# A change to a kernel

A Trainium2 kernel in Tile. Each change is traced through the code before it is run; then its result is given, and at the end why.

## The inputs

From the reference program:

~~~python
D_MODEL = 1024
BATCH = 1
SEQ = 256
DEPTH = 2
CONV_W = D_MODEL // 4
CONV_WIDTH = 31
DIFF_HEADS = 4
DIFF_HD = D_MODEL // 16
DIFF_VD = 2 * DIFF_HD
DN_HEADS = 4
DN_HD = D_MODEL // 16
DN_CONV = 5
DN_CHUNK = 64
Q_BLOCK = 128
ROPE_THETA = 10000.0
MIX_WIDTH = CONV_W + DIFF_HEADS * DIFF_VD + DN_HEADS * DN_HD
D_FF = 11 * D_MODEL // 4
N_EXPERTS = 8
TOP_K = 2
D_FF_EXPERT = 7 * D_MODEL // 2
N_DENSE = (DEPTH + 1) // 2
N_MOE = DEPTH // 2
DEEPNORM_ALPHA = (2 * DEPTH) ** 0.25
DEEPNORM_BETA = (8 * DEPTH) ** -0.25
LN_EPS = 1e-5
PROJ_SIZES = (2 * CONV_W,
              DIFF_HEADS * 2 * DIFF_HD,
              DIFF_HEADS * 2 * DIFF_HD,
              DIFF_HEADS * DIFF_VD,
              3 * DN_HEADS * DN_HD,
              DN_HEADS * DN_HD,
              2 * DN_HEADS,
              2 * DN_HEADS)
PROJ_DIM = sum(PROJ_SIZES)
DEPTH_2 = 1
GRID_W = 64
N_HEADS = 8
N_KV_HEADS = 2
HEAD_DIM = 64
GQA_GROUP = N_HEADS // N_KV_HEADS
LRU_BLOCKS = 8
LRU_C = 8.0
def setup_inputs(seed=0):
    out = dict(first_inputs(seed))
    for name, value in second_inputs(seed + 1).items():
        if name != "x":
            out[name + "_2"] = value
    return out
def setup_inputs(seed=0):
    import zlib
    import numpy as np
    out = dict(_drawn_inputs(seed))
    spreads = {}
    factors = {'conv_dw_b': 2.954,
     'conv_ln_g': 5.244,
     'conv_ln_b': 4.141,
     'diff_subln_g': 4.656,
     'dn_norm_g': 8.0,
     'norm1_g_2': 3.325,
     'q_norm_g_2': 25.804,
     'k_norm_g_2': 29.026,
     'ba_f_2': 64.0,
     'bx_f_2': 33.913,
     'ba_b_2': 64.0,
     'bx_b_2': 46.804,
     'norm2_g_2': 14.404,
     'up_conv_b_2': 29.499,
     'final_g_2': 7.941,
     'lru_conv_b_2': 7.78}
    for name, (base, spread) in spreads.items():
        noise = np.random.default_rng([zlib.crc32(name.encode()), seed]).standard_normal(out[name].shape)
        drawn = base * np.exp(spread * noise) if base else spread * noise
        out[name] = __import__('jax').numpy.asarray(drawn.astype(out[name].dtype))
    for name, factor in factors.items():
        out[name] = (out[name] * factor).astype(out[name].dtype)
    return out
~~~

## The kernel

This version passes the check below. Parts that the changes do not touch are left out, as marked.

~~~python
import math
from contextlib import ExitStack, nullcontext
import numpy as np
import concourse.bass as bass
import concourse.tile as tile
from concourse import mybir
from concourse._compat import with_exitstack
F32 = mybir.dt.float32
F32R = mybir.dt.float32r
I32 = mybir.dt.int32
AF = mybir.ActivationFunctionType
OP = mybir.AluOpType
AX = mybir.AxisListType
PSUM = bass.MemoryType.PSUM
S = 256
D = 1024
P = 128
# ... lines 18 to 28 left out
WIDE = 192
MORE = 3
KT = D // P
ALPHA = 4.0 ** 0.25
LN_EPS = 1e-5
UNIT = 4 * 272
CONST_COLS = {}
def constants():
# ... lines 37 to 39 left out
    same = half[:, None] == half[None, :]
    m = np.arange(64)
    out = []
    def put(name, a):
# ... lines 44 to 84 left out
class K:
    def __init__(self, tc, ctx, a):
        self.tc, self.ctx, self.a = tc, ctx, a
        self.nc = tc.nc
        self.V, self.A, self.G, self.T = self.nc.vector, self.nc.scalar, self.nc.gpsimd, self.nc.tensor
        self.const = self.pool("const", 1)
        self.wp = self.pool("wp", 1)
        self.xp = self.pool("xp", 1)
        self.ps = ctx.enter_context(tc.tile_pool(name="ps", bufs=1, space=PSUM))
        self.n = 0
        self.chunk = 0
        self.raws = [(self.wp, 3)]
# ... lines 97 to 104 left out
    def pool(self, name, bufs):
        return self.ctx.enter_context(self.tc.tile_pool(name=name, bufs=bufs))
# ... lines 107 to 111 left out
    def c(self, name, pat=None, **kw):
        o, n = CONST_COLS[name]
        a, b, t = [x for x in self.cst if x[0] <= o < x[1]][-1]
        ap = t[:, o - a:o - a + n]
        return ap.rearrange(pat, **kw) if pat else ap
    def bank(self, tag="mm", bufs=None):
        self.n += 1
        bufs = bufs or 4
        return self.ps.tile([P, 512], F32, tag=tag, name=f"{tag}{self.n}", bufs=bufs)
    def load(self, ap, n=4096):
        src = self.raws[self.chunk % len(self.raws)]
        self.chunk += 1
        raw = src[0].tile([P, 4096], F32, tag="raw", name=f"raw{self.chunk}", bufs=src[1]) if isinstance(src, tuple) else src
        self.nc.sync.dma_start(raw[:, :n], ap)
        return raw
    def split(self, src, shape, H=None, L=None, eng=None):
        self.n += 1
        hold = None
        if H is None:
            a, b = shape
            if self.hold:
                eng, hold = self.hold.pop(0)
            H = self.wp.tile([P, UNIT], F32R, tag="wH", name=f"wH{self.n}", bufs=4)[:, :a * b].rearrange(
                "p (a b) -> p a b", a=a)
            L = self.wp.tile([P, UNIT], F32R, tag="wL", name=f"wL{self.n}", bufs=4)[:, :a * b].rearrange(
                "p (a b) -> p a b", a=a)
        self.A.copy(H, src)
        with self.tc.issue_after(hold.ins) if hold else nullcontext():
            (eng or self.V).tensor_tensor(L, src, H.bitcast(F32), OP.subtract)
        return H, L
    def mm3(self, out, lh, ll, rh, rl, start, stop):
        self.T.matmul(out, lhsT=lh, rhs=rh, start=start, stop=False)
        self.T.matmul(out, lhsT=lh, rhs=rl, start=False, stop=False)
        return self.T.matmul(out, lhsT=ll, rhs=rh, start=False, stop=stop)
    def transpose(self, out, in_):
        n = in_.shape[0]
        self.tlast = self.T.transpose(out, in_, self.c("ident")[:n, :n])
    def rsqrt(self, out, src, scale, eps):
        self.V.tensor_scalar(out, src, scale, eps, op0=OP.mult, op1=OP.add)
        n = out.shape[1]
        return self.G.tensor_tensor(out, out, self.half_neg.to_broadcast([P, n]), OP.pow)
    def to_T(self, xn, HT, LT, width=D, t=None, tag="mm"):
# ... lines 154 to 157 left out
        else:
            for k in range(0, width // P, m):
# ... lines 160 to 165 left out
                last = self.V.tensor_tensor(LT[o], v, HT[o].bitcast(F32), OP.subtract)
# ... lines 167 to 170 left out
    def load_x(self, xT, xH, xL):
        for i in range(2):
            ks = slice(i * 4, i * 4 + 4)
# ... lines 174 to 180 left out
    def copy(self, name, out, in_):
        e = self.step(name)
        (e.copy if e is self.A else e.tensor_copy)(out, in_)
    def scale(self, name, out, in_, by):
        e = self.step(name)
        e.mul(out, in_, by) if e is self.A else e.tensor_scalar(out, in_, by, None, op0=OP.mult)
    def proj_T2(self, b, src, xH, xL, pat=None):
        for j in range(2):
            H, L = self.split(src[:, :, j * P:j * P + P], (KT, P), eng=self.unit_eng(pat))
            for k in range(KT):
                last = self.mm3(b[:, j * 256:j * 256 + 256], H[:, k], L[:, k], xH[:, k, :], xL[:, k, :], k == 0,
                                k == KT - 1)
        return last
    def proj_nat(self, outs, src, m, xH, xL, k0=0, first=0, last=KT - 1, pat=None):
        n, N = src.shape[1:]
        for j0 in range(0, n, m):
            H, L = self.split(src[:, j0:j0 + m], (m, N), eng=self.unit_eng(pat))
# ... lines 198 to 202 left out
    def layer_norm(self, r, t, g, b, add=None):
        V = self.V
# ... lines 205 to 227 left out
    def rms(self, xn, t, g, dst, add=None):
# ... lines 229 to 241 left out
    def warm(self, n, after=None):
        b = self.bank()
        z = self.zero[:, None, :].to_broadcast([P, 4, P])
        with self.tc.issue_after(after.ins) if after else nullcontext():
            for i in range(n):
                last = self.T.matmul(b.rearrange("p (a b) -> p a b", a=4), lhsT=self.zero, rhs=z, start=i == 0, stop=i == n - 1)
        return last
    def finish(self, xn, p, mm, HT, LT, after=None):
# ... lines 250 to 259 left out
        V = self.V
        ax, ex, z2 = (self.sm(list(x.shape), tag + c, 1) for c in "abc")
        V.scalar_tensor_tensor(ax, x, -1.0, x, op0=OP.mult, op1=OP.max)
        self.A.activation(ex, ax, AF.Exp, scale=-1.0)
        V.tensor_scalar(ax, ex, 2.0, None, op0=OP.add)
# ... lines 265 to 270 left out
        V.scalar_tensor_tensor(out, out, 1.0, ex, op0=OP.add, op1=OP.mult)
        V.tensor_scalar(ax, x, 0.0, None, op0=OP.max)
        V.scalar_tensor_tensor(out, out, 2.0, ax, op0=OP.mult, op1=OP.add)
    def sm(self, shape, tag, bufs=4):
        self.n += 1
        return self.mp.tile(shape, F32, tag="sm_" + tag, name=f"sm_{tag}{self.n}", bufs=bufs)
    def wk(self, cols, tag, bufs):
        self.n += 1
        return self.mp.tile([P, cols], F32, tag=tag, name=f"{tag}{self.n}", bufs=bufs)
    def mixer(self, layer, xn, xH, xL, after):
        V, A, G, T, a = self.V, self.A, self.G, self.T, self.a
# ... lines 282 to 284 left out
        def part(o, cols):
            r = self.load(w_in[P * o:P * (o + KT * cols)].rearrange("(p n) -> p n", p=P), KT * cols)
            return r[:, 0:KT * cols].rearrange("p (k f) -> p k f", k=KT)
# ... lines 288 to 324 left out
        held = None
# ... lines 326 to 335 left out
        acc = [[self.bank("acc") for n in range(2)] for t in range(2)]
# ... lines 337 to 342 left out
        after = after()
# ... lines 344 to 358 left out
    def gates(self, rows, shared):
        V, A, G, T = self.V, self.A, self.G, self.T
# ... lines 361 to 376 left out
        V.tensor_scalar(beta, beth, 1.0, 0.5, op0=OP.add, op1=OP.mult)
        V.tensor_scalar(beth, beta, 0.5, None, op0=OP.mult)
# ... lines 379 to 381 left out
        shared.update(beta=beta, beth=beth, g=g, mb=mb, E=E)
# ... lines 383 to 406 left out
    def deltanet(self, kz, qv, pp, rows, yH, yL, shared):
        V, A, G, T = self.V, self.A, self.G, self.T
# ... lines 409 to 447 left out
        def chunks(w, dst, m):
            bs = [self.bank("acc"), self.bank("acc")]
            for e in range(2):
                r = slice(e * 64, e * 64 + 64)
                for t in range(2):
                    for hp in range(2):
                        for h2 in range(2):
                            cs = slice(t * P + h2 * 64, t * P + h2 * 64 + 64)
                            o = (t * 2 + hp) * 64
                            T.matmul(bs[e][h2 * 64:h2 * 64 + 64, o:o + 64], lhsT=kT[r, hp, cs], rhs=w[r, hp, cs],
                                     start=True, stop=True)
            for e in range(2):
                ev = lambda ap: ap.rearrange("p (d r e m) -> p d r e m", d=2, e=2, m=64)[:, :, :, e]
                kv = bs[e][:, None, 0:256].rearrange("p o (r m) -> p o r m", m=64).to_broadcast([P, 2, 4, 64])
                V.tensor_tensor(ev(dst), kv, ev(m), OP.mult)
# ... lines 463 to 547 left out
        for r in range(8):
            for q in range(4):
                up = q % 2 == 0
                s = r if up else 8 + r
                src = qs[q + 1] if up else qs[q - 1]
# ... lines 553 to 592 left out
        V.tensor_scalar(eG8, eG, 0.125, None, op0=OP.mult)
# ... lines 594 to 618 left out
        for d in range(2):
# ... lines 620 to 623 left out
            for h2 in range(2):
                src = b[hv[h2]].rearrange("p (t n) -> p t n", t=2)
# ... lines 626 to 629 left out
        for h2 in range(2):
            hs = hv[h2]
# ... lines 632 to 644 left out
        for st in range(4):
# ... lines 646 to 659 left out
            if st < 3:
                Sn = self.wk(256, "S", 2).rearrange("p (d e n) -> p d e n", d=2, e=2)
                for d, (t, h2, hs) in enumerate(where):
                    if st:
                        V.tensor_tensor(Sn[:, d], St[:, d], dS[:, h2, d, t, :, None].to_broadcast([P, 2, 64]), OP.mult)
                    for h in range(4):
                        T.matmul(xb[h2][hv[h % 2], 128 + (h // 2) * 64:192 + (h // 2) * 64], lhsT=kd[hs, d * 8 + t * 4 + h],
                                 rhs=vnew[hs, h // 2, h % 2], start=True, stop=True)
# ... lines 668 to 672 left out
            for d, (t, h2, hs) in enumerate(where):
                for h in range(4):
                    e, c = h % 2, (t * 2 + h // 2) * 64
                    if st:
                        T.matmul(o[e][hs, c:c + 64], lhsT=qdT[hv[e], d, t, h // 2, hs], rhs=St[hv[e], d, h // 2],
                                 start=False, stop=st == 3 and e != h2 and h >= 2)
                    c += 256 * (e != h2)
                    T.matmul(o[h2][hs, c:c + 64], lhsT=QK[hs, d * 8 + t * 4 + h], rhs=vnew[hs, h // 2, e],
# ... lines 681 to 688 left out
        for h2 in range(2):
            self.copy("oc", o4[hv[h2], ::1 - 2 * h2], b4(h2, o[h2]))
# ... lines 691 to 705 left out
    def conv_branch(self, raw, xH, xL, pp, yH, yL, layer):
        V, A, G, T = self.V, self.A, self.G, self.T
        cb = []
        raw = raw()
        for u in range(2):
            b = self.bank()
            self.proj_T2(b, raw[:, :, u * 256:u * 256 + 256], xH, xL, pat=PATS[layer][4])
            cb.append(b.rearrange("p (j s) -> p j s", j=2))
# ... lines 714 to 721 left out
        A.activation(th, cb[1], AF.Tanh, scale=0.5)
# ... lines 723 to 725 left out
        acc = cv()
        yield
        prod = self.wk(1024, "t32", 1).rearrange("p (k s) -> p k s", k=4)
        for j in range(2):
            tw = w[:, j * 31:j * 31 + 31]
            A.activation(acc[:, j], cp[:, j, 15:271], AF.Identity, scale=tw[:, 15:16], bias=wb[:, j:j + 1])
# ... lines 732 to 735 left out
            else:
                for k0, n in ((0, 4), (4, 4), (8, 4), (12, 3), (16, 4), (20, 4), (24, 4), (28, 3)):
                    win = cp[:, j, k0:k0 + 256]
                    win = bass.AP(tensor=win.tensor, offset=win.offset, ap=[win.ap[0], [1, n], [1, 256]])
# ... lines 740 to 759 left out
        for t in range(2):
            ts = slice(t * P, (t + 1) * P)
# ... lines 762 to 765 left out
        for j in range(2):
            A.activation(th[:, j], acc[:, j], AF.Tanh, scale=hg[:, j:j + 1], bias=hg[:, 2 + j:3 + j])
            A.activation(u[:, j], acc[:, j], AF.Identity, scale=g[:, j:j + 1], bias=lb[:, j:j + 1])
        V.scalar_tensor_tensor(u, th, 1.0, u, op0=OP.add, op1=OP.mult)
# ... lines 770 to 773 left out
        self.split(v, None, yH[:, 0:2], yL[:, 0:2])
    def diff_attention(self, raws, xH, xL, rows, lambda_init, yH, yL, layer):
        V, A, G, T = self.V, self.A, self.G, self.T
# ... lines 777 to 782 left out
        V.reduce_sum(l2, pr, axis=AX.X)
# ... lines 784 to 787 left out
        for i in range(2):
            bs = [self.bank(), self.bank()]
            self.proj_nat(bs, raws(i), 2, xH, xL, pat=PATS[layer][1 + i])
            dst = self.wk(1024, "aT", 2).rearrange("p (h s) -> p h s", h=4)
            for t in range(2):
# ... lines 793 to 802 left out
                self.copy(f"rot{i}", dst[:, :, t * P:(t + 1) * P], b.rearrange("p (h s) -> p h s", h=4))
            qkT.append(dst)
# ... lines 805 to 807 left out
        self.proj_nat(bs, raws(2), 2, xH, xL, pat=PATS[layer][3])
        v = self.wk(1024, "av", 1).rearrange("p (t n) -> p t n", t=2)
        for t in range(2):
            self.copy("vv", v[:, t], bs[t])
        yield
        for t in range(2):
            for hp in range(2):
                if t + hp:
                    yield last
                hs = slice(2 * hp, 2 * hp + 2)
# ... lines 818 to 828 left out
                for h in range(2):
                    for m in range(2):
                        A.activation(pt[:, m, h], sh[m][:, h], AF.Exp, bias=mx[:, m, h:h + 1], scale=0.125,
# ... lines 832 to 841 left out
                self.copy("pT", pT, sh[0])
                for h in range(2):
                    for k in range(2):
                        last = T.matmul(ob[:, h * P:(h + 1) * P], lhsT=pT[:, h, k * P:(k + 1) * P],
# ... lines 846 to 852 left out
                for h in range(2):
                    ds = slice(h * P, (h + 1) * P)
                    V.scalar_tensor_tensor(yd[:, ds], ob[:, ds], rs[:, h:h + 1], gs, op0=OP.mult, op1=OP.mult)
                    self.transpose(sb[0][:, ds], yd[:, ds])
                o = (slice(None), slice(4 + 2 * hp, 6 + 2 * hp), slice(t * P, (t + 1) * P))
                self.split(sb[0][:, 0:256].rearrange("p (k s) -> p k s", k=2), None, yH[o], yL[o])
        yield last
    def ffn_wide(self, xH, xL, chunks, post, after):
        acc = [[self.bank("acc") for n in range(2)] for t in range(2)]
        total = sum(c[0] for c in chunks) // 2
        units, pend = [], []
        def down(items, after=None):
            HL = [(i, j, hH, hL, self.split(src[:, j:j + 1], (1, D))) for hH, hL, src, i in items for j in range(2)]
            for t in range(2):
                ts = slice(t * P, (t + 1) * P)
                for n in range(2):
                    for i, j, hH, hL, (H, L) in HL:
                        ns = slice(n * 512, n * 512 + 512)
                        mm = self.mm3(acc[t][n], hH[:, j, ts], hL[:, j, ts], H[:, 0, ns], L[:, 0, ns],
                                 i == 0 and j == 0, i == total - 1 and j == 1)
                if after:
                    after(t, acc[t], mm)
        f0 = 0
        for nf, pa, pb, pd in chunks:
            cols = nf * P
            ra, rb, rd = (self.load(p, KT * cols) for p in (pa, pb, pd))
            ra, rb = (r[:, :KT * cols].rearrange("p (k f) -> p k f", k=KT) for r in (ra, rb))
            rd = rd[:, :KT * cols].rearrange("p (f d) -> p f d", d=D)
            for u in range(nf // 2):
                banks = []
                for r in (ra, rb):
                    b = self.bank()
                    self.proj_T2(b, r[:, :, u * 256:u * 256 + 256], xH, xL)
                    banks.append(b)
                h = post(banks[0], banks[1], f0 + 2 * u)
                self.n += 1
                hH = self.mp.tile([P, 2, S], F32R, tag="hH", name=f"hH{self.n}", bufs=2)
                hL = self.mp.tile([P, 2, S], F32R, tag="hL", name=f"hL{self.n}", bufs=2)
                self.split(h, None, hH, hL)
                units.append((hH, hL, rd[:, 2 * u:2 * u + 2], len(units)))
                if 1 < len(units) < total:
                    down(units[-2:-1])
            f0 += nf
        down(units[-2:], after)
    def swiglu(self, ba, bb, f):
        s = self.wk(512, "ff", 3)
        self.A.activation(s, ba, AF.Silu)
        self.V.tensor_tensor(s, s, bb, OP.mult)
        return s.rearrange("p (j s) -> p j s", j=2)
    def logits(self, t, xH, xL):
# ... lines 903 to 905 left out
        ts = slice(t * P, (t + 1) * P)
        for k in range(KT):
            self.T.matmul(bv, lhsT=xH[:, k, ts], rhs=self.rr[:, k], start=k == 0, stop=False)
            last = self.T.matmul(bv, lhsT=xL[:, k, ts], rhs=self.rr[:, k], start=False, stop=k == KT - 1)
        if t == 1 and WARM[2]:
            self.warm(WARM[2], last)
    def route(self):
        V, A, G, T, a = self.V, self.A, self.G, self.T, self.a
# ... lines 914 to 920 left out
        self.consts(self.mp, CONST_COLS["split2"], CONSTS.shape[1])
# ... lines 922 to 928 left out
        A.copy(lg, bv[:, :, 0:8])
# ... lines 930 to 933 left out
        def pick(dst, src, mx):
            V.reduce_max(mx, src, axis=AX.X)
            V.tensor_tensor(eq, src, bc(mx), OP.is_equal)
# ... lines 937 to 940 left out
            V.scalar_tensor_tensor(dst, dst, 0.0, eq, op0=OP.is_equal, op1=OP.mult)
# ... lines 942 to 947 left out
        V.tensor_scalar(g1, e2, 1.0, None, op0=OP.add)
        V.reciprocal(g1, g1)
        V.tensor_tensor(e2, e2, g1, OP.mult)
        V.tensor_tensor(comb, sel1, bc(g1), OP.mult)
        V.tensor_tensor(l2, sel, bc(e2), OP.mult)
        V.tensor_tensor(comb, comb, l2, OP.add)
        V.tensor_tensor(sel, sel, sel1, OP.add)
        V.tensor_copy(zs[:, 1], sel[:, 0])
        V.tensor_tensor(zs[:, 2], sel[:, 0], sel[:, 1], OP.add)
        b = self.bank()
        T.matmul(b[:, 0:24], lhsT=self.c("before"), rhs=selz, start=True, stop=False)
        T.matmul(b[:, 0:24], lhsT=self.c("ones"), rhs=zs, start=False, stop=True)
        place = s8("place")
        V.scalar_tensor_tensor(place, b[:, 0:16].rearrange("p (t e) -> p t e", t=2), 1.0, sel, op0=OP.add, op1=OP.mult)
        V.tensor_scalar(place, place, -1.0, None, op0=OP.add)
        cnt = take([P, 8])
        V.tensor_copy(cnt, b[:, 16:24])
        c7 = cnt[:, 1:8]
        ahead, tie = take([P, 7, 7]), take([P, 7, 7])
        ca, cb = c7[:, None, :].to_broadcast([P, 7, 7]), c7[:, :, None].to_broadcast([P, 7, 7])
        V.tensor_tensor(ahead, ca, cb, OP.is_gt)
        V.tensor_tensor(tie, ca, cb, OP.is_equal)
        V.tensor_tensor(tie, tie, self.c("low8", "p (e f) -> p e f", e=8)[:, 0:7, 0:7], OP.mult)
        V.tensor_tensor(ahead, ahead, tie, OP.add)
        rank = take([P, 7])
        V.reduce_sum(rank, ahead, axis=AX.X)
        io = self.c("iota")
        R = ahead
        V.tensor_tensor(R, rank[:, None, :].to_broadcast([P, 7, 7]), io[:, 0:7, None].to_broadcast([P, 7, 7]), OP.is_equal)
        def by_rank(dst, src, n):
            for i in range(n):
                V.tensor_tensor(tie, R, src(i)[:, None, :].to_broadcast([P, 7, 7]), OP.mult)
                V.reduce_sum(dst(i), tie, axis=AX.X)
        ids, ns = take([P, 7]), take([P, 7])
        by_rank(lambda i: ids, lambda i: io[:, 1:8], 1)
        idi = self.xp.tile([P, 8], I32, name="idi")
        V.tensor_copy(idi[:, 0:7], ids)
        pl, cm = self.xp.tile([P, 2, 8], F32, name="pl"), s8("cm")
        V.tensor_copy(pl[:, :, 0:1], place[:, :, 0:1])
        V.tensor_copy(cm[:, :, 0:1], comb[:, :, 0:1])
        by_rank(lambda i: pl[:, i, 1:8], lambda i: place[:, i, 1:8], 2)
        by_rank(lambda i: cm[:, i, 1:8], lambda i: comb[:, i, 1:8], 2)
# ... lines 990 to 1037 stand in the diff
                self.transpose(b[:, t * P:(t + 1) * P], oh[:, t, sl].bitcast(F32))
            for t in range(2):
                T.matmul(b[:, 256:258], lhsT=oh[:, t, sl], rhs=cmp_[:, t, r], start=t == 0, stop=t == 1)
            o = self.mp.tile([P, S], F32R, tag="ohT", name=f"ohT{self.n}", bufs=2)
            V.tensor_copy(o, b[:, 0:S])
            ohT.append(o)
            gc = self.sm([P, 2], "gc")
            V.tensor_copy(gc, b[:, 256:258])
            V.tensor_tensor(gc[:, 0:1], gc[:, 0:1], gc[:, 1:2], OP.add)
            gcs.append(gc)
        yield
        for i, (gc, acc) in enumerate(zip(gcs, accs())):
            h = tile(D, "rscr" if i else "yH")
            h = [h[:, ns] for ns in half]
            l = [self.wk(512, "ff", 3).bitcast(F32R) for n in half] if i else [tile(D, "yL")]
            l = l if i else [l[0][:, ns] for ns in half]
            for n in range(2):
                A.activation(h[n], acc[n], AF.Copy, scale=gc[:, 0:1])
                V.scalar_tensor_tensor(l[n], acc[n], gc[:, 0:1], h[n].bitcast(F32), op0=OP.mult, op1=OP.subtract)
            ys.append((h, l))
        yield
        for t in range(2):
            for n in range(2):
                b = self.bank()
                for i in range(len(slots)):
                    for j, y in enumerate(ys[i]):
# ... lines 1064 to 1153 stand in the diff
        self.raws, self.chunk = [(self.wp, 3)] * 3 + [(self.mp, MORE)] * MORE, 0
        xnH = self.mp.tile([P, 2, D], F32R, tag="xnH", name="xnH")
        xnL = self.mp.tile([P, 2, D], F32R, tag="xnL", name="xnL")
        with self.tc.issue_after(self.last.ins):
# ... lines 1158 to 1184 stand in the diff
        mm = self.warm(WARM[3]) if WARM[3] else None
        for t in range(2):
            self.layer_norm(xn, t, g, b)
        for t in range(2):
            p, *_ = self.rms(xn, t, g2, h)
        xH, xL = self.xT_tiles("b2")
        self.finish(h, p, mm, xH, xL)
        return xH, xL, ahead
    def block2_loads(self, n0, n1):
        parts = {"l": [(0, 512)], "q": [(512, 512), (1024, 256)], "y": [(1280, 512)]}
        order = sorted(parts, key=ORDER2.index)
        raws = []
        for g in order:
            for o, n in parts[g]:
                if n0 <= len(raws) < n1:
                    r = self.load(self.a["w_in2"][P * KT * o:P * KT * (o + n)].rearrange("(p n) -> p n", p=P), KT * n)
                    raws.append((g, r[:, 0:KT * n].rearrange("p (k f) -> p k f", k=KT)))
                else:
                    raws.append((g, None))
        return [r for r in raws if r[1] is not None]
    def block2_in(self, xn, xH, xL, ahead):
        V, A, G, T, a = self.V, self.A, self.G, self.T, self.a
        lp = self.mp.tile([P, 44], F32, tag="lp", name="lp")
        A.dma_start(lp, a["lru_p"])
        gr = self.mp.tile([P, 128], F32, tag="gr", name="gr")
        A.dma_start(gr, a["qk_g"].partition_broadcast(P))
        self.consts(self.mp, CONST_COLS["split"], CONST_COLS["split2"])
        lw = self.mp.tile([P, 16, P], F32, tag="lw", name="lw")
        A.dma_start(lw, a["lru_w"])
        yH, yL = self.xT_tiles("b2y")
        left = self.block2_loads(3, 4)
        raws = lambda g: [r for n, r in ahead + left if n == g]
        gy = self.wk(1024, "gy", 1).rearrange("p (j s) -> p j s", j=4)
        gens = {
            "y": self.lru_gate(raws("y")[0], xH, xL, gy),
            "l": self.lru(raws("l")[0], xH, xL, yH, yL, lp, lw, gy),
            "q": self.gqa(*raws("q"), xH, xL, yH, yL, gr),
        }
        for g in ORDER2:
            next(gens[g], None)
        for g in gens:
            assert next(gens[g], 0) == 0, g
        acc = [[self.bank("acc") for n in range(2)] for t in range(2)]
        wos = [self.load(a["w_out2"][n])[:, :4096].rearrange("p (k f) -> p k f", k=KT) for n in range(2)]
# ... lines 1229 to 1231 left out
        HL = [(n, k, self.split(wos[n][:, k:k + 2], (2, 512))) for n in range(2) for k in (0, 2)]
        h = self.wk(2048, "h2", 1).rearrange("p (t d) -> p t d", t=2)
        g, rms = self.row(a["rows2"][1]), []
        for t in range(2):
            ts = slice(t * P, (t + 1) * P)
            for n, k, (H, L) in HL:
                for j in range(2):
                    mm = self.mm3(acc[t][n], yH[:, k + j, ts], yL[:, k + j, ts], H[:, j], L[:, j], False, k + j == 3)
            rms.append(self.rms(xn, t, g, h, lambda n, r: V.tensor_tensor(r, r, acc[t][n], OP.add)))
            p = next(rms[t])
        for r in rms:
            list(r)
        self.finish(h, p, mm, yH, yL)
        return h, yH, yL
    def block2(self, xn, xH, xL, ahead):
        V, A, G, T, a = self.V, self.A, self.G, self.T, self.a
        h, xH, xL = self.block2_in(xn, xH, xL, ahead)
        up = self.mp.tile([P, 48 * 4], F32, tag="upp", name="upp")
        A.dma_start(up, a["up_p"])
        cw = up[:, 0:144].rearrange("p (f k) -> p f k", k=3)
        def post(bg, bv, f):
            outs = []
            for b, f0 in ((bg, f), (bv, f + 24)):
                s = self.wk(1024, "l4", 8)[:, 0:512]
                for j in range(2):
                    d, sr, fj = s[:, j * 256:j * 256 + 256], b[:, j * 256:j * 256 + 256], f0 + j
                    A.activation(d, sr, AF.Identity, scale=cw[:, fj, 1:2], bias=up[:, 144 + fj:145 + fj])
                    V.scalar_tensor_tensor(d[:, 1:], sr[:, :-1], cw[:, fj, 0:1], d[:, 1:], op0=OP.mult, op1=OP.add)
                    V.scalar_tensor_tensor(d[:, :-1], sr[:, 1:], cw[:, fj, 2:3], d[:, :-1], op0=OP.mult, op1=OP.add)
                outs.append(s)
# ... lines 1262 to 1266 left out
        def after(t, acc, mm):
            rms.append(self.rms(xn, t, g, h, lambda n, r: V.tensor_tensor(r, r, acc[n], OP.add)))
            next(rms[t])
# ... lines 1270 to 1280 left out
    def lru(self, rx, xH, xL, yH, yL, lp, lw, gy):
        V, A, G, T, a = self.V, self.A, self.G, self.T, self.a
        cw, cb, gb, lam = lp[:, 0:16], lp[:, 16:20], lp[:, 20:36], lp[:, 36:44]
        t4 = lambda tag="l4", bufs=8: self.wk(1024, tag, bufs).rearrange("p (j s) -> p j s", j=4)
        xc = t4("xc", 1)
        for u in range(2):
            b = self.bank("acc")
            self.proj_T2(b, rx[:, :, u * 256:u * 256 + 256], xH, xL, pat=PATS2[1])
            for j in range(2):
                jj, src = 2 * u + j, b[:, j * 256:j * 256 + 256]
                d = xc[:, jj]
                w = lambda i: cw[:, jj * 4 + i:jj * 4 + i + 1]
                A.activation(d, src, AF.Identity, scale=w(2), bias=cb[:, jj:jj + 1])
                for i in (0, 1, 3):
                    off = i - 2
                    lo, hi = max(0, -off), S - max(0, off)
                    V.scalar_tensor_tensor(d[:, lo:hi], src[:, lo + off:hi + off], w(i), d[:, lo:hi], op0=OP.mult, op1=OP.add)
# ... lines 1298 to 1301 left out
        V.tensor_scalar(gh, gb, 0.5, None, op0=OP.mult)
# ... lines 1303 to 1307 left out
        for d in range(2):
            for g in range(2):
                for u in range(2):
                    b = self.bank("acc")
                    for j in range(2):
                        i = (d * 2 + g) * 4 + 2 * u + j
                        T.matmul(b[:, j * 256:j * 256 + 256], lhsT=lw[:, i], rhs=xc[:, 2 * u + j], start=True, stop=True)
                        A.activation(ri[d][g][:, 2 * u + j], b[:, j * 256:j * 256 + 256], AF.Tanh, bias=gh[:, i:i + 1], scale=0.5)
            for j in range(4):
                s = sc[:, 0, d * 4 + j:d * 4 + j + 1]
                A.activation(ths[d][:, j], ri[d][0][:, j], AF.Tanh, scale=s, bias=s)
            for j in range(4):
                ae, s = ri[d][0][:, j], sc[:, 1, d * 4 + j:d * 4 + j + 1]
                A.activation(ae, ae, AF.Exp, scale=s, bias=s)
# ... lines 1322 to 1324 left out
        hs = []
        for d in range(2):
# ... lines 1327 to 1330 left out
            st = 0 if d == 0 else S - 1
# ... lines 1332 to 1334 left out
            for j in range(4):
                rv = slice(None) if d == 0 else slice(None, None, -1)
                V.tensor_tensor_scan(th[:, j, rv], ae[:, j, rv], sq[:, j, rv], 0.0, OP.mult, OP.add)
            hs.append(th)
            yield
        V.tensor_tensor(hs[0], hs[0], hs[1], OP.add)
        V.scalar_tensor_tensor(hs[0], hs[0], 0.5, gy, op0=OP.mult, op1=OP.mult)
        self.split(hs[0], None, yH[:, 4:8], yL[:, 4:8])
    def gqa(self, rq, rkv, xH, xL, yH, yL, gr):
        V, A, G, T, a = self.V, self.A, self.G, self.T, self.a
        tabs = []
        for i in range(2):
# ... lines 1347 to 1353 left out
            tabs.append((cg, sg))
        def normed(b, t, n, tab):
# ... lines 1356 to 1366 left out
            for x in range(2):
                xs = slice(x * 32, x * 32 + 32)
# ... lines 1369 to 1380 left out
        for t in range(2):
# ... lines 1382 to 1385 left out
            A.copy(qT[:, :, t * P:(t + 1) * P], b.rearrange("p (j s) -> p j s", j=4))
# ... lines 1387 to 1389 left out
        for t in range(2):
            A.copy(v[:, t], bs[t][:, 128:256])
# ... lines 1392 to 1394 left out
            A.copy(kT[:, t * P:(t + 1) * P], b[:, 0:P])
        for t in range(2):
            for jp in range(2):
# ... lines 1398 to 1410 left out
                for e in range(2):
                    for i in range(2):
                        A.activation(pt[:, e, i], s4[e][:, i], AF.Exp, bias=mx[:, e, i:i + 1], scale=0.125,
                                     accum_out=sm[:, e, i:i + 1])
                for e in range(2):
                    for i in range(2):
                        for k in range(2):
                            ks = slice(k * P, k * P + P)
                            self.transpose(s4[e][:, i, ks], pt[:, e, i, ks])
                    (V.tensor_copy, A.copy)[e](pT[:, e], s4[e])
# ... lines 1421 to 1433 left out
                o = (slice(None), slice(jp, 4, 2), slice(t * P, (t + 1) * P))
                self.split(yt, None, yH[o], yL[o])
@with_exitstack
def forward(ctx, tc, a):
# ... lines 1438 to 1440 left out
    xn = k.xp.tile([P, 2, D], F32, name="xn")
    lnr = a["ln"]
    for layer in range(2):
        with tc.tile_pool(name=f"mix{layer}", bufs=1, reuse_waits="tile") as k.mp:
            xH, xL = k.mixer(layer, xn, xH, xL, lambda: k.after_mixer(layer, xn))
        with tc.tile_pool(name=f"ffn{layer}", bufs=1, reuse_waits="tile") as k.mp:
            if layer == 0:
                f, chunks, o = a["ffn"], [], 0
                for nf in (4, 4, 4, 4, 4, 2):
                    n = P * nf * D
                    chunks.append([nf] + [f[o + j * n:o + j * n + n].rearrange("(p n) -> p n", p=P) for j in range(3)])
# ... lines 1452 to 1454 left out
                def after(t, acc, mm):
                    p = k.add_norm(xn, t, acc, g, b)
                    if t == 1:
                        k.finish(xn, p, mm, nH, nL)
                k.ffn_wide(xH, xL, chunks, k.swiglu, after)
                xH, xL = nH, nL
            else:
                xH, xL, ahead = k.moe(xn)
    with tc.tile_pool(name="b2", bufs=1, reuse_waits="tile") as k.mp:
        k.block2(xn, xH, xL, ahead)
def tiles(w, cols, groups=None):
    k, n = w.shape
    w = w.reshape(k // P, P, n).transpose(1, 0, 2)
    return [np.ascontiguousarray(w[:, :, o:o + m]).reshape(-1) for o, m in cols]
# ... lines 1469 to 1471 left out
def pack(i):
    f = {k: np.asarray(v) for k, v in i.items()}
    out = {"cst": CONSTS}
    x = f["x"][0]
    out["xT"] = np.ascontiguousarray(x.T.reshape(KT, P, S).transpose(1, 0, 2))
    out["xn"] = np.ascontiguousarray(x.reshape(2, P, D).transpose(1, 0, 2))
    w_in, mp, mr, wo = [], [], [], []
    for l in range(2):
        w = f["w_in"][l]
        c, q, k, v, dn, z, ba = (slice(a, b) for a, b in
# ... lines 1482 to 1484 left out
        w_in.append(np.concatenate(tiles(w2, [(512, 256), (0, 512), (768, 272)] + [(1040 + 512 * j, 512) for j in range(4)])))
        mp.append(np.concatenate([a.reshape(P, -1) for a in (
            chan(f["conv_dw"][l]), chan(f["conv_dw_b"][l]), chan(f["conv_ln_g"][l]), chan(f["conv_ln_b"][l]),
            chan(f["dn_conv"][l]), f["conv_pw"][l].reshape(2, P, 256).transpose(1, 0, 2))], 1))
        mr.append(np.concatenate([f["dn_norm_g"][l], f["dn_a_log"][l].ravel(), f["dn_dt_bias"][l].ravel(),
# ... lines 1490 to 1492 left out
        wo.append(np.stack([t.reshape(P, 4096) for t in tiles(o, [(0, 512), (512, 512)])]))
    out["w_in"], out["mix_p"], out["mix_r"], out["w_o"] = (np.ascontiguousarray(np.stack(a)) for a in (w_in, mp, mr, wo))
    out["ln"] = np.ascontiguousarray(np.stack([f["ln1_g"], f["ln1_b"], f["ln2_g"], f["ln2_b"]], 1))
    def gated(wa, wb, wd, nfs):
        parts, o = [], 0
        for nf in nfs:
            n = nf * P
            parts += tiles(wa[:, o:o + n], [(0, n)]) + tiles(wb[:, o:o + n], [(0, n)])
            parts.append(np.ascontiguousarray(wd[o:o + n].reshape(nf, P, D).transpose(1, 0, 2)).reshape(-1))
            o += n
        return np.concatenate(parts)
    out["ffn"] = gated(f["ffn_w1"][0], f["ffn_w3"][0], f["ffn_w2"][0], (4, 4, 4, 4, 4, 2))
    out["router"] = np.ascontiguousarray(f["router_w"][0].reshape(KT, P, 8).transpose(1, 0, 2))
# ... lines 1506 to 1543 left out
~~~

## The check

Each version is built for the chip and then run in the instruction-level simulator with its race detector on. The run must end, and the outputs must be finite and agree with the reference within bounds. A version can fail by a data race, a semaphore race, a deadlock, NaN or inf, wrong values, a read of memory that it has not written, or a refusal by the build. The simulator fills memory that was never written with NaN and refuses most reads of bytes that still belong to an earlier tile. Tile gives a tile its slot at its first write; tiles of one tag take their slots in the order in which the code first writes them, while other ready work may be reordered; a deadlock over slots is found when the kernel is built.

## Change 1, to the kernel above

~~~diff
--- before.py
+++ after.py
@@ -990,48 +990,51 @@
         by_rank(lambda i: ns, lambda i: c7, 1)
         V.tensor_tensor(ns[:, 1:2], ns[:, 1:2], cnt[:, 0:1], OP.max)
         V.scalar_tensor_tensor(ns[:, 1:2], ns[:, 0:1], P - WIDE, ns[:, 1:2], op0=OP.add, op1=OP.max)
+        V.scalar_tensor_tensor(ns[:, 1:2], ns[:, 3:4], 64.0, ns[:, 1:2], op0=OP.add, op1=OP.max)
         V.tensor_copy(idi[:, 7:8], ns[:, 1:2])
         cmp_ = self.xp.tile([P, 2, 8, 2], F32R, name="combp")
         A.copy(cmp_[:, :, :, 0], cm)
         V.tensor_tensor(cmp_[:, :, :, 1], cm, cmp_[:, :, :, 0].bitcast(F32), OP.subtract)
         return pl, cmp_, idi
-    def gather(self, xnH, xnL, pl, cols, wide=False, into=None):
+    def gather(self, xnH, xnL, pl, parts, into=None):
         V, A, T = self.V, self.A, self.T
-        w = [P, WIDE - P, WIDE - P] if wide else [S // len(cols)] * len(cols)
         if into is None:
             self.n += 1
             into = [self.mp.tile([P, 2, S], F32R, tag="oh", name=f"oh{self.n}", bufs=2), *self.xT_tiles(f"g{self.n}")]
         oh, gH, gL = into
         for t in range(2):
-            for i, (r, slot0) in enumerate(cols):
-                last = V.tensor_scalar(oh[:, t, sum(w[:i]):sum(w[:i + 1])], self.c("iota")[:, 0:w[i]], float(slot0),
-                                       pl[:, t, r:r + 1], op0=OP.add, op1=OP.is_equal)
-        if not wide and cols[0] == (0, 0):
+            for over, r, slot0 in parts:
+                for o in ((P, P + 64) if over else (0,)):
+                    last = V.tensor_scalar(oh[:, t, o:o + (64 if over else P)], self.c("iota")[:, 0:64 if over else P],
+                                           float(slot0), pl[:, t, r:r + 1], op0=OP.add, op1=OP.is_equal)
+        if parts[0] == (False, 0, 0):
             self.hold = [(self.V, last)] * HOLD0
-        for k in range(0, KT, 2):
+        c0 = P if parts[0][0] else 0
+        w = P * (not parts[0][0]) + 64 * parts[-1][0]
+        m = 4 if w <= P else 2
+        for k in range(0, KT, m):
+            ks = slice(k, k + m)
             for src, low in ((xnH, False), (xnL, True)):
                 b = self.bank()
-                for kk in range(2):
+                v = b.rearrange("p (k s) -> p k s", k=m)[:, :, 0:w]
+                for kk in range(m):
                     for t in range(2):
-                        T.matmul(b[:, kk * 256:kk * 256 + 256], lhsT=src[:, t, (k + kk) * P:(k + kk + 1) * P], rhs=oh[:, t],
+                        T.matmul(v[:, kk], lhsT=src[:, t, (k + kk) * P:(k + kk + 1) * P], rhs=oh[:, t, c0:c0 + w],
                                  start=t == 0, stop=t == 1)
-                v = b.rearrange("p (k s) -> p k s", k=2)
-                ks = slice(k, k + 2)
                 if not low:
-                    n = WIDE if wide else S
-                    A.copy(gH[:, ks, 0:n], v[:, :, 0:n])
-                elif wide:
-                    V.tensor_copy(gL[:, ks, 0:P], v[:, :, 0:P])
-                    V.tensor_copy(gH[:, ks, WIDE:S], v[:, :, WIDE:S])
+                    A.copy(gH[:, ks, c0:c0 + w], v)
                 else:
-                    V.tensor_copy(gL[:, ks], v)
-        return oh, gH, gL
-    def scatter(self, oh, cmp_, r, slots, accs, xacc, scale=1.0):
+                    if c0 == 0:
+                        V.tensor_copy(gL[:, ks, 0:P], v[:, :, 0:P])
+                    if c0 + w > P:
+                        V.tensor_copy(gH[:, ks, P + 64:S], v[:, :, w - 64:w])
+        return into
+    def scatter(self, oh, cmp_, slots, accs, xacc, scale=1.0):
         V, A, T = self.V, self.A, self.T
         tile = lambda n, tag: self.mp.tile([P, n], F32R, tag=tag, name=f"{tag}{self.n}", bufs=1)
         half = [slice(n * 512, n * 512 + 512) for n in range(2)]
         ohT, gcs, ys = [], [], []
-        for sl in slots:
+        for r, sl in slots:
             self.n += 1
             b = self.bank()
             for t in range(2):
@@ -1064,90 +1067,127 @@
                         T.matmul(b, lhsT=ohT[i][:, t * P:(t + 1) * P], rhs=y[n], start=i == 0 and j == 0,
                                  stop=i == len(slots) - 1 and j == 1)
                 V.scalar_tensor_tensor(xacc[:, t, half[n]], xacc[:, t, half[n]], scale, b, op0=OP.mult, op1=OP.add)
-    def experts(self, jobs, cmp_, xacc):
+    def experts(self, groups, xnH, xnL, pl, cmp_, xacc, between=None):
         V, A, T = self.V, self.A, self.T
-        over = slice(P, 2 * P)
-        pend = None
+        main, over = slice(0, P), slice(P, 2 * P)
+        state = {}
         def mm2(out, lh, rh, rl, start, stop):
             T.matmul(out, lhsT=lh, rhs=rh, start=start, stop=False)
             T.matmul(out, lhsT=lh, rhs=rl, start=False, stop=stop)
-        def down(job, c, hH, hL, hO, rd):
-            wide = job[4]
+        def down(job, c, hs, rd):
+            rd = rd.rearrange("p (f d) -> p f d", d=D)
             if c == 0:
-                self.acc = [[self.bank("acc") for n in range(2)] for i in range(1 + wide)]
-            rd = rd.rearrange("p (f d) -> p f d", d=D)
+                for o in hs:
+                    state["acc"][o] = [self.bank("acc") for n in range(2)]
             for j in range(4):
                 H, L = self.split(rd[:, j:j + 1], (1, D))
                 for n in range(2):
                     ns = slice(n * 512, n * 512 + 512)
                     ends = (c == 0 and j == 0, c == 6 and j == 3)
-                    self.mm3(self.acc[0][n], hH[:, j], hL[:, j], H[:, 0, ns], L[:, 0, ns], *ends)
-                    if wide:
-                        mm2(self.acc[1][n], hO[:, j], H[:, 0, ns], L[:, 0, ns], *ends)
-        def scatter(job, oh):
-            return self.scatter(oh, cmp_, job[0], [job[3], over] if job[4] else [job[3]], lambda: self.acc, xacc, job[5])
-        got, rest = jobs[0][2](), None
-        for i, job in enumerate(jobs):
-            r, w, gather, sl, wide, scale = job
-            if gather:
-                oh, gH, gL = got
-            for c in range(7):
-                raws = [self.load(w(c, j)) for j in range(2)]
-                rd = pend and self.load(pend[0][1](pend[1], 2))
-                put = pend and pend[1] == 6 and scatter(pend[0], pend[3])
-                if put:
+                    for o, h in hs.items():
+                        acc = state["acc"][o][n]
+                        if o:
+                            mm2(acc, h[:, j], H[:, 0, ns], L[:, 0, ns], *ends)
+                        else:
+                            self.mm3(acc, h[0][:, j], h[1][:, j], H[:, 0, ns], L[:, 0, ns], *ends)
+        steps = [(g, j, c) for g in groups for j, c in g[2]]
+        first = {id(g): (g[2][0], g[2][-1]) for g in groups}
+        pend, rest, into = None, None, None
+        def gather(g, only=None):
+            nonlocal into
+            parts = sorted(p for w, ps in g[0] for p in ps) if only is None else only
+            into = self.gather(xnH, xnL, pl, parts, into if only and only[0][0] else None)
+        late = None
+        for n, (g, j, c) in enumerate(steps):
+            w, parts = g[0][j]
+            if between and g is groups[1]:
+                between()
+                between = None
+            if (j, c) == first[id(g)][0]:
+                if len(g) > 3:
+                    gather(g, g[3])
+                    late = [p for p in sorted(p for w_, ps in g[0] for p in ps) if p not in g[3]]
+                elif n == 0:
+                    gather(g)
+                oh, gH, gL = into
+            if late and late[0] in parts:
+                gather(g, late)
+                late = None
+            raws = [self.load(w(c, i)) for i in range(2)]
+            put = None
+            if pend:
+                (g0, j0, c0), hs = pend
+                rd = self.load(g0[0][j0][0](c0, 2))
+                if (j0, c0) == first[id(g0)][1]:
+                    slots = [(r, over if o else main) for o, r, s in sorted(p for w_, ps in g0[0] for p in ps)]
+                    put = self.scatter(state["oh"], cmp_, slots, lambda: [state["acc"][o] for o in sorted(state["acc"])],
+                                       xacc, g0[1])
                     next(put)
-                banks, others = [], []
-                for j in range(2):
+            banks, others = [], []
+            kinds = [o for o, r, s in parts]
+            for i in range(2):
+                if False in kinds:
                     banks.append(self.bank())
-                    if wide:
-                        others.append(self.bank())
-                    x = raws[j].rearrange("p (k f) -> p k f", k=KT)
-                    for k in range(KT):
-                        if k % 2 == 0:
-                            H, L = self.split(x[:, k:k + 2], (2, 512))
-                        self.mm3(banks[j], gH[:, k, sl], gL[:, k, sl], H[:, k % 2], L[:, k % 2], k == 0, k == KT - 1)
-                        if wide:
-                            mm2(others[j], gH[:, k, over], H[:, k % 2], L[:, k % 2], k == 0, k == KT - 1)
-                    if j == 0 and rest:
-                        list(rest)
-                        rest = None
+                if True in kinds:
+                    others.append(self.bank())
+                x = raws[i].rearrange("p (k f) -> p k f", k=KT)
+                for k in range(KT):
+                    if k % 2 == 0:
+                        H, L = self.split(x[:, k:k + 2], (2, 512))
+                    ends = (k == 0, k == KT - 1)
+                    if banks:
+                        self.mm3(banks[i], gH[:, k, main], gL[:, k, main], H[:, k % 2], L[:, k % 2], *ends)
+                    if others:
+                        mm2(others[i], gH[:, k, over], H[:, k % 2], L[:, k % 2], *ends)
+                if i == 0 and rest:
+                    list(rest)
+                    rest = None
+            if banks:
                 s = self.wk(512, "ff", 3)
                 A.activation(s, banks[0], AF.Silu)
                 V.tensor_tensor(s, s, banks[1], OP.mult)
-                if wide:
-                    so = [self.wk(512, "ff", 3) for j in range(2)]
-                    A.copy(so[0], others[0])
-                    V.tensor_copy(so[1], others[1])
-                if c == 6 and i + 1 < len(jobs) and jobs[i + 1][2]:
-                    got = jobs[i + 1][2]()
-                if pend:
-                    down(pend[0], pend[1], *pend[2], rd)
-                if put:
-                    next(put)
-                    rest = put
+            if others:
+                so = [self.wk(512, "ff", 3) for i in range(2)]
+                A.copy(so[0], others[0])
+                V.tensor_copy(so[1], others[1])
+            if n + 1 < len(steps) and steps[n + 1][0] is not g and len(steps[n + 1][0]) < 4:
+                gather(steps[n + 1][0])
+            if pend:
+                down(j0, c0, hs, rd)
+            hs = {}
+            self.n += 1
+            if banks:
                 b = self.bank()
-                for j in range(4):
-                    self.transpose(b[:, j * P:(j + 1) * P], s[:, j * P:(j + 1) * P])
-                self.n += 1
+                for i in range(4):
+                    self.transpose(b[:, i * P:(i + 1) * P], s[:, i * P:(i + 1) * P])
                 hH = self.mp.tile([P, 4, P], F32R, tag="hH", name=f"hH{self.n}", bufs=1)
                 hL = self.mp.tile([P, 4, P], F32R, tag="hL", name=f"hL{self.n}", bufs=1)
-                hO = None
                 self.split(b.rearrange("p (f s) -> p f s", f=4), None, hH, hL)
-                if wide:
-                    b = self.bank()
-                    for j in range(2):
-                        for f in range(4):
-                            T.matmul(b[:, j * 256 + f * 64:j * 256 + f * 64 + 64], lhsT=so[j][:, f * P:(f + 1) * P],
-                                     rhs=self.c("fold"), start=True, stop=True)
-                    s = self.wk(512, "ff", 3)[:, 0:256]
-                    A.activation(s, b[:, 0:256], AF.Silu)
-                    V.tensor_tensor(s, s, b[:, 256:512], OP.mult)
-                    hO = self.mp.tile([P, 4, P], F32R, tag="hO", name=f"hO{self.n}", bufs=1)
-                    self.split(s.rearrange("p (f s) -> p f s", f=4), None, hO[:, :, 0:64], hO[:, :, 64:P])
-                pend = (job, c, (hH, hL, hO), oh)
-        down(pend[0], pend[1], *pend[2], self.load(w(6, 2)))
-        list(scatter(pend[0], pend[3]))
+                hs[False] = (hH, hL)
+            if others:
+                b = self.bank()
+                for i in range(2):
+                    for f in range(4):
+                        T.matmul(b[:, i * 256 + f * 64:i * 256 + f * 64 + 64], lhsT=so[i][:, f * P:(f + 1) * P],
+                                 rhs=self.c("fold"), start=True, stop=True)
+                s = self.wk(512, "ff", 3)[:, 0:256]
+                A.activation(s, b[:, 0:256], AF.Silu)
+                V.tensor_tensor(s, s, b[:, 256:512], OP.mult)
+                hO = self.mp.tile([P, 4, P], F32R, tag="hO", name=f"hO{self.n}", bufs=1)
+                self.split(s.rearrange("p (f s) -> p f s", f=4), None, hO[:, :, 0:64], hO[:, :, 64:P])
+                hs[True] = hO
+            if put:
+                next(put)
+                rest = put
+            if (j, c) == first[id(g)][0]:
+                state.update(acc={}, oh=oh)
+            pend = ((g, j, c), hs)
+        (g0, j0, c0), hs = pend
+        rd = self.load(g0[0][j0][0](c0, 2))
+        slots = [(r, over if o else main) for o, r, s in sorted(p for w_, ps in g0[0] for p in ps)]
+        put = self.scatter(state["oh"], cmp_, slots, lambda: [state["acc"][o] for o in sorted(state["acc"])], xacc, g0[1])
+        down(j0, c0, hs, rd)
+        list(put)
     def moe(self, xn):
         V, A, nc, a = self.V, self.A, self.nc, self.a
         w = a["moe"]
@@ -1158,27 +1198,33 @@
             for t in range(2):
                 self.split(xn[:, t], None, xnH[:, t], xnL[:, t], eng=self.G)
         pl, cmp_, idi = self.route()
-        regs = [None] + [nc.sync.value_load(idi[0:1, r:r + 1], min_val=0, max_val=7) for r in range(7)]
+        regs = {}
         def part(r):
             if r == 0:
                 return lambda c, j: w[0, c, j]
-            return lambda c, j: w[bass.ds(regs[r], 1), c, j].rearrange("o p n -> (o p) n")
-        halves = [slice(0, P), slice(P, 2 * P)]
-        def gather(*cols, wide=False):
-            return lambda: self.gather(xnH, xnL, pl, cols, wide)
-        most = nc.values_load(idi[0:1, 7:8], min_val=0, max_val=S)
-        jobs = [(0, part(0), gather((0, 0), (0, P)), halves[0], False, ALPHA),
-                (1, part(1), gather((1, 0), (1, P), (1, P), wide=True), halves[0], True, 1.0)]
-        jobs += [(r, part(r), None if r % 2 else gather((r, 0), (r + 1, 0)), halves[r % 2], False, 1.0) for r in range(2, 8)]
-        self.experts(jobs, cmp_, xn)
+            def ap(c, j):
+                if r not in regs:
+                    regs[r] = nc.sync.value_load(idi[0:1, r - 1:r], min_val=0, max_val=7)
+                return w[bass.ds(regs[r], 1), c, j].rearrange("o p n -> (o p) n")
+            return ap
+        def pair(n, o, scale, order=None, now=None):
+            order = order or [(j, c) for c in range(7) for j in range(2)]
+            g = ([(part(n[0]), [(False, *n)]), (part(o[0]), [(True, *o)])], scale, order)
+            return g if now is None else (*g, now)
+        most = []
+        chunks = lambda j: [(j, c) for c in range(7)]
+        lead = [(0, 0), (0, 1)] + [x for c in range(5) for x in ((1, c), (0, c + 2))] + [(1, 5), (1, 6)]
+        self.experts([pair((0, 0), (4, 0), ALPHA, lead, [(False, 0, 0)]), pair((2, 0), (5, 0), 1.0),
+                      ([(part(1), [(False, 1, 0), (True, 1, P)])], 1.0, chunks(0)),
+                      pair((3, 0), (6, 0), 1.0), ([(part(7), [(True, 7, 0)])], 1.0, chunks(0))], xnH, xnL, pl, cmp_, xn,
+                     lambda: most.append(nc.values_load(idi[0:1, 7:8], min_val=0, max_val=S)))
         self.raws = [(self.wp, 3)]
         ahead = self.block2_loads(0, 3)
         g = self.row(a["ln"][1, 2], "rscr")
         self.raws = [(self.mp, MORE)]
-        with self.tc.If(most > P):
-            rest = [[(0, P), (2, P)], [(3, P), (1, WIDE)]]
-            self.experts([(cols[i][0], part(cols[i][0]), None if i else gather(*cols), halves[i], False, 1.0)
-                          for cols in rest for i in range(2)], cmp_, xn)
+        with self.tc.If(most[0] > P):
+            self.experts([([(part(r), [(False, r, s)])], 1.0, chunks(0)) for r, s in (
+                (0, P), (1, WIDE), (2, P), (3, P), (4, 64), (5, 64), (6, 64), (7, 64))], xnH, xnL, pl, cmp_, xn)
         self.raws = [(self.wp, 3)]
         b, g2 = self.row(a["ln"][1, 3], "yL"), self.row(a["rows2"][0], "yH")
         h = self.mp.tile([P, 2, D], F32, tag="xnH", name="h1", bufs=1)
~~~

### Trace

1. The diff, in order.
 - `route`: one added `V.scalar_tensor_tensor` on `ns[:, 1:2]`, reading `ns[:, 3:4]`, ahead of the copy into `idi[:, 7:8]`.
 - `gather`: takes `parts` of (over, r, slot0). It writes `oh` columns 0:128, or 128:192 and 192:256, then `gH`/`gL` per window `c0:c0 + w`, through "mm" banks.
 - `scatter`: each slot now carries its own rank `r`.
 - `experts`: steps over groups; `state["acc"]`, tags "hH", "hL", "hO" (one buffer each), "ff" (three), "oh" (two), "acc" banks.
 - `moe`: lazy `value_load` per rank, `most` loaded in `between`, eight jobs inside the `If`.

2. The `ns` threshold. `ns` is [P, 7], the sorted counts of ranks 1 to 7, so column i is rank i+1. `ns[:, 3:4]` is rank 4, the largest of ranks 4 to 7. Ranks 4 to 7 have capacity 64, so `n4 + 64 > 128` means overflow. Rank 1 has 128 + 64 = 192: `ns[:, 0:1] + (P - WIDE)` is n1 - 64, above 128 when n1 > 192. Column 1 is max(n2, n0, ...), and n3 <= n2. All ranks are covered. In and out share the same [P, 1] bytes elementwise, which is a plain in-place update.

3. The overflow jobs: (0,P), (1,192), (2,P), (3,P), then (4..7, 64). Each covers 128 slots more: rank 4 reaches 192, and n4 <= 512/4 = 128 as fourth of the sorted counts (total 512). Rank 1 reaches 320. Rank 0 is 256. All tokens are covered.

4. Comparison in `gather`: `iota + slot0 == pl`. For over, both 64-wide windows hold the same one-hot, columns 128:192 and 192:256. Operands: iota is [P, n] SBUF, `pl[:, t, r:r + 1]` a pointer scalar; output F32R in SBUF. This matches the earlier form. The first group's call has `parts[0] == (False, 0, 0)`, so `self.hold` is set with the last compare, and splits pop it.

5. Windows. Only main: c0 = 0, w = 128*1 + 64*False = 128, m = 4; `v` is [P, 4, 128] and fills the bank. Only over: parts[0][0] True, c0 = 128, w = 0 + 64 = 64, m = 4; `v` takes the first 64 of each 128 columns. Both: w = 192, m = 2; `v` is [P, 2, 192] of 256-wide slots. Each accumulation group runs t = 0 then t = 1 back to back before the next kk starts, so a `start` that clears bits over the bank hits no open group. Every read column is written: `oh[:, t, c0:c0 + w]` covers 128:192 only for over; 192:256 is read later by `scatter`.

6. Evacuation. Low and over: `gH[:, ks, 192:256] = v[:, :, w - 64:w]`. For w = 192 this is 128:192 of the low product; for w = 64, columns 0:64. `A.copy(gH[:, ks, c0:c0 + w], v)` fills 128:192. So `gH[..., 128:256]` is high then low halves, the "over" operand. gL 128:256 is never written, and never read: over uses `mm2(others, gH[:, k, over], ...)`. Main reads `gL[:, k, main]`, written under c0 == 0. Closed by `if c0 == 0`.

7. Group 1, first trips. `steps[0]` is (0,0) with `len(g) > 3`, so `gather(g, [(False,0,0)])`: `only[0][0]` is False, so a new `into`. `late` = sorted parts not in g[3]: [(True, 4, 0)]. Step (0,1): `late[0] in parts`? parts are [(False, 0, 0)]: no. Step (1,0): parts [(True, 4, 0)], yes; `gather(g, late)` passes `into`, filling 128:256 of the same tiles. `oh, gH, gL` are unchanged objects. Does writing later into `gH` break against earlier readers? Different columns, and Tile tracks them either way.

8. Nested closure: `nonlocal into` refers to `into` in `experts`, assigned before the def. In `gather(g, only)` the inner function shadows `self.gather`'s name only locally. `late` is a plain local of `experts`. The comprehension `for w_, ps` avoids overwriting `w`. In `gather`, `for w, ps` lies inside a generator and has its own scope.

9. The accumulator allocation in `down`. "acc" has bufs = 4 by default. Group 1: pend (0,0) is drained at step 1, c0 = 0, hs {False}: two banks. `state["acc"]` was set to {} by `state.update(acc={}, oh=oh)` at the end of step 0, after `down`. Job 1 chunk 0 adds two more for True. Ends: c == 0 j == 0 starts, c == 6 j == 3 stops. `lead` holds (0,0),(0,1),(1,0),(0,2),(1,1),(0,3),(1,2),(0,4),(1,3),(0,5),(1,4),(0,6),(1,5),(1,6): 14 steps, each chunk once. `first[id(g)][1]` is (1,6).

10. Group boundary, step 14, (0,0) of group 2. pend = ((g1,1,6), hs{True}). `put = self.scatter(state["oh"], ..., lambda, ..., g1[1])`, then `next(put)` runs to the first yield, the ohT part. Scale `ALPHA` stays with group 1. Then `down(1, 6, {True})` uses c = 6 and the old acc. Then the second `next(put)`: `accs()` is called here with old `state["acc"]`, before `state.update(acc={})`. `zip(gcs, accs())` evacuates 4 banks. `sorted` on keys False, True gives main then over, matching the slots sorted with False first. Then `rest = put` is finished in step 15 after i == 0. The next group's acc banks are first written in step 15's `down`, after the evacuation was written. In order.

11. The `oh` life. Group 2's gather happens in step 13 (`steps[14][0] is not g`, length 3), taking "oh" slot two; group 1's `oh` is read by scatter at step 14. Group 3's gather comes at step 27, reusing slot one, whose last reader was step 14's ohT. Does `gather` read at step 13 overwrite `gH`? `into` is a new `xT_tiles(f"g{n}")`; buffer counts there are left out. Group 1's last reads of `gH` are at step 13's up-matmuls, written before the gather call. `oh, gH, gL = into` is reassigned only at the group's first step. Old order was the same: gather after the last chunk's matmuls.

12. `state["oh"]` at step 14's scatter: set at step 0's end, still group 1's, while local `oh` has become group 2's. Correct.

13. `hs` and `hH` with one buffer: `down(j0, c0, hs, rd)` precedes the new hH write in each step. hs for an over-only step holds only hO; the pending of the previous main step was drained in the same step. Per step, one pending: good. Loads: raws 2 then rd, three "raw" buffers of `wp` plus the MORE ones.

14. "ff" with three buffers. Main takes s; wide step takes s, so0, so1, then a further `s` [0:256] after so were read by fold matmuls. Sequence in a wide step: s(1), so0(2), so1(3), then s' reuses s's slot, released after the transposes, written before. At a boundary with put, `scatter` uses l of two "ff" tiles when i == 1. In group 3's first step s, so0 and so1 hold all three slots; the second `next(put)`, which takes two more, now stands after the transposes and the fold matmuls, so those three have their last readers written already. Those l tiles are read by `rest`, finished at `if i == 0 and rest`, before the next step's `s`. No cycle forms.

15. Registers. `regs[r]` is loaded at first use by `nc.sync.value_load(idi[0:1, r - 1:r])`; rank r's id is `ids[r - 1]`, the same cell as the old list. Ranks used before the `If` are 4, 2, 5, 1, 3, 6, 7: all seven, so nothing inside the `If` creates one conditionally. `most` is filled when `g is groups[1]`, well before `most[0] > P`. `idi[:, 7:8]` is written in `route`.

16. Last single group, (True, 7, 0): a fresh `into` with gL never written. Is it read? Only `if banks:` reads it, and `banks` is empty as False is not in kinds. `oh[:, t, over]` is read by `scatter`, both halves written in step 4's loop. Its one slot uses "yH"/"yL", with `accs` a single pair.

17. Inside the `If`, `self.raws = [(self.mp, MORE)]`: two raws and one rd per step, three slots, rd freed by `down` before the next step's loads. The group's `gather(g)` runs at n == 0, later ones at boundaries. `parts[0]` is (False, 0, 128), so no hold is set.

18. The fold arithmetic for ranks 4 to 7: `others` rows 0:64 hold high x, rows 64:128 low x; `fold` adds them, hO splits the result, acc rows repeat the pattern, and `ohT` sums both. Gates come from `cmp_[:, t, r]` with the slot's own r.

19. Weighing: every slot cycle, index and window traced closes. The riskiest new access is the over-only window, where `gL` stays unwritten and `gH` 192:256 comes from `v[:, :, w - 64:w]`; `if banks:` and `if c0 + w > P` close it. Residual risk lies in left-out buffer counts of `xT_tiles` and in the late write into tiles already being read. The forecast is a pass.

Verdict before the run: it passes the check (chance of passing: 77 in 100).

### Result

The version passed the check. It also gave the right result on a Trainium2 chip.

## Why change 1 passed

A near version deadlocked:

~~~text
DeadlockException: Deadlock detected!
Tile rscr2141_16297 (needed by I-14214, BassTileConditionalBlock from kernel.py::1228) is waiting for a slot of tag 'rscr' of pool 'ffn1' (bufs=1); all of that tag's slots are held by row1836_14212.
Tile raw340_22157 (needed by I-22158, InstDMACopy from kernel.py::125) is waiting for a slot of tag 'raw' of pool 'wp' (bufs=3); all of that tag's slots are held by raw169_14206, raw170_14208, raw171_14210.
If the tiles on a line above must be live at the same time, raise bufs= for their tag or give some of them another tag.
  line 1589, in kernel: with tile.TileContext(nc) as tc:
~~~

From that version to this one:

~~~diff
--- before.py
+++ after.py
@@ -1098,10 +1098,4 @@
             parts = sorted(p for w, ps in g[0] for p in ps) if only is None else only
             into = self.gather(xnH, xnL, pl, parts, into if only and only[0][0] else None)
-        def flush(p):
-            (g, j, c), hs, rd, put = p
-            down(j, c, hs, rd)
-            if put:
-                next(put)
-            return put
         late = None
         for n, (g, j, c) in enumerate(steps):
@@ -1160,7 +1154,5 @@
                 gather(steps[n + 1][0])
             if pend:
-                rest = flush(((g0, j0, c0), hs, rd, put))
-            if (j, c) == first[id(g)][0]:
-                state.update(acc={}, oh=oh)
+                down(j0, c0, hs, rd)
             hs = {}
             self.n += 1
@@ -1185,4 +1177,9 @@
                 self.split(s.rearrange("p (f s) -> p f s", f=4), None, hO[:, :, 0:64], hO[:, :, 64:P])
                 hs[True] = hO
+            if put:
+                next(put)
+                rest = put
+            if (j, c) == first[id(g)][0]:
+                state.update(acc={}, oh=oh)
             pend = ((g, j, c), hs)
         (g0, j0, c0), hs = pend
@@ -1227,6 +1224,6 @@
         self.raws = [(self.mp, MORE)]
         with self.tc.If(most[0] > P):
-            self.experts([pair((0, P), (4, 64), 1.0), pair((2, P), (5, 64), 1.0), pair((3, P), (6, 64), 1.0),
-                          pair((1, WIDE), (7, 64), 1.0)], xnH, xnL, pl, cmp_, xn)
+            self.experts([([(part(r), [(False, r, s)])], 1.0, chunks(0)) for r, s in (
+                (0, P), (1, WIDE), (2, P), (3, P), (4, 64), (5, 64), (6, 64), (7, 64))], xnH, xnL, pl, cmp_, xn)
         self.raws = [(self.wp, 3)]
         b, g2 = self.row(a["ln"][1, 3], "yL"), self.row(a["rows2"][0], "yH")
~~~

The easiest place to break is tag "rscr" across the `If`. `g = self.row(a["ln"][1, 2], "rscr")` is filled before the `If` and read after it by `self.layer_norm(xn, t, g, b)`, so it holds the tag's one slot throughout. `scatter` allocates `tile(D, "rscr" if i else "yH")`, so any group with two slots needs "rscr" as well.

The rule is in the message: a tile waits when all slots of its tag are held. The near version put pairs such as `pair((0, P), (4, 64), 1.0)` inside the `If`. Its message names an rscr tile needed by the conditional block, with the slot held by `row1836_14212`. The block cannot finish before that row is released, and the row is released only after the block.

Here each fallback group has one part, `[(part(r), [(False, r, s)])]`. `scatter` then runs only i = 0 and takes "yH" and "yL", whose rows `b` and `g2` are loaded after the block. The pairs before the `If` may use "rscr", because the row is loaded after them.

The raw line is likely a consequence. The main pass makes 56 × 3 = 168 loads, `ahead` takes raw169 to raw171, the four pairs make another 168, and raw340 is then the first load after the block. The move of `next(put)` was not run alone, and the message names no "ff" tile.

The trace in hindsight. None of them decided the real risk, though. Step 16 noted that rank 7's one slot uses "yH"/"yL", and step 17 walked the `If` for raw slots, the place of the gathers and the hold only. Neither noticed the row holding "rscr" over the block, so the pass was forecast without closing its main danger, and step 19 put the riskiest access in the over-only window. Step 14's "ff" order holds. The result settles the doubt on the left-out buffer counts of `xT_tiles` and on the late gather into tiles already in use, at least as far as passing goes; steps 11 and 19 left those open.

To carry over. When work inside a Tile `If` changes, list every tile filled before the block and read after it, and check that nothing inside allocates from the same single-buffer tag, including allocations reached only when a group has a second slot.
